# A change to a kernel

A Trainium2 kernel in raw Bass. Each change is traced through the code before it is run; then its result is given, and at the end why.

## The inputs

From the reference program:

~~~python
D_MODEL = 1024
BATCH = 1
SEQ = 512
DEPTH = 2
DEC_BATCH = 1
DEC_SEQ = 32
PAST_LEN = 1024
CHUNK = 64
N_EVEN = (DEPTH + 1) // 2
N_ODD = DEPTH // 2
D_A = D_MODEL // 2
D_B = D_MODEL // 2
CONV_A_WIDTH = 31
POOL_WINDOWS = (2, 4, 8, 16)
N_POOL_GROUPS = len(POOL_WINDOWS)
D_POOL_GROUP = D_B // N_POOL_GROUPS
POOL_BUF = max(POOL_WINDOWS) - 1
D_IN_EVEN = 2 * D_A + D_B
D_C = D_MODEL
CONV_C_WIDTH = 3
PEER_HEADS = 8
PEER_NKEYS = 128
PEER_EXPERTS = PEER_NKEYS * PEER_NKEYS
PEER_TOPK = 16
PEER_DQ = 256
PEER_DHALF = PEER_DQ // 2
PEER_BLOCK = 128
N_MOD = 6
EPS = 1e-6
kernel_name = 'hybrid_conv_pool_peer_stream_step'
~~~

The reference program's inputs, by name, type and shape:

~~~text
x_prompt: float32 [1, 512, 1024]
x_sample: float32 [1, 32, 1024]
state_conv_a: float32 [1, 1, 30, 512]
state_pool_b: float32 [1, 1, 15, 512]
state_conv_c: float32 [1, 1, 2, 1024]
c_prompt: float32 [1, 1024]
c_sample: float32 [1, 1024]
norm_mix_g: float32 [2, 1024]
norm_ffn_g: float32 [2, 1024]
w_ada: float32 [2, 1024, 6144]
b_ada: float32 [2, 6144]
w_in_even: float32 [1, 1024, 1536]
dw_a: float32 [1, 31, 512]
db_a: float32 [1, 512]
ln_a_g: float32 [1, 512]
ln_a_b: float32 [1, 512]
w_pool: float32 [1, 4, 128, 128]
pool_scale: float32 [1, 512]
w_out_even: float32 [1, 1024, 1024]
w_in_odd: float32 [1, 1024, 3072]
dw_c: float32 [1, 3, 1024]
w_out_odd: float32 [1, 1024, 1024]
peer_wq: float32 [2, 1024, 2048]
peer_k1: float32 [2, 8, 128, 128]
peer_k2: float32 [2, 8, 128, 128]
peer_u: float32 [2, 16384, 1024]
peer_v: float32 [2, 16384, 1024]
final_g: float32 [1024]
~~~

## The kernel

This version passes the check below. Parts that the changes do not touch are left out, as marked.

~~~python
from contextlib import ExitStack, contextmanager
import numpy as np
import concourse.bass as bass
from concourse import mybir
ALU = mybir.AluOpType
ACT = mybir.ActivationFunctionType
AX = mybir.AxisListType
F32 = mybir.dt.float32
F16 = mybir.dt.float16
U32 = mybir.dt.uint32
P = 128
D = 1024
KD = D // P
LAYERS = 2
NP_, NS_ = 512, 32
T = NP_ + NS_
# ... lines 17 to 19 left out
KA = DA // P
# ... lines 21 to 23 left out
HEADS, NKEYS, TOPK = 8, 128, 16
# ... lines 25 to 29 left out
PAIRS = 4
U_SCALE, W_SCALE = 32.0, 16.0
GROUPS = NKEYS // 4
BODIES = GROUPS // 2
AHEAD = GROUPS
SUB = 8
# ... lines 36 to 47 stand in the diff
EARLY = 4
FIRST_SLOTS = (0, 2, 1, 3)
# ... lines 50 to 57 left out
ODD_ORDER = (2, 3, 4, 5, 0, 1)
EA_PAD, EB_PAD, EC_PAD = WA - 1, PB, WC - 1
EA_W, EB_W, EC_W = T + 2 * EA_PAD, T + 2 * EB_PAD, T + 2 * EC_PAD
# ... lines 61 to 71 left out
    def at(self, ahead=0):
# ... lines 73 to 92 left out
class Walk:
# ... lines 94 to 97 left out
        (self.act if reader == "act" else self.dve).n += n
        return self.use.n - 1
# ... lines 100 to 111 stand in the diff
    for tile in ROUTE:
        for i in range(SPAN[tile]):
            for j in range(4):
                block[m, j] = n
# ... lines 116 to 133 left out
TURN_NO = {_t: ROUTE.index(_t) + 1 for _t in ROUTE}
# ... lines 135 to 147 left out
def place(u):
    return PAIR_OF[u]
# ... lines 150 to 166 left out
FIRST_USES = POOL_AT + KA + 1
def _schedule():
    use = act = 0
    pairs = [u % (PAIRS - 1) for u in range(FIRST_USES)]
# ... lines 171 to 197 left out
def build(nc, xT, vectors, state_a, state_b, state_c, w_pool, keys, whole_w, split_w, U, V,
          out_y, out_ap, out_as, out_bp, out_bs, out_cp, out_cs, gates_dram, act_dram, x_dram):
    with ExitStack() as ctx:
        def sb(name, shape, dt=F32):
            return ctx.enter_context(nc.sbuf_tensor(name, shape, dt))
        def sem(name):
            return ctx.enter_context(nc.semaphore(name))
        X = sb("X", [P, KD, T])
        H = sb("H", [P, KD, T])
        ACCF = sb("ACC", [P, KD * T])
        ACC = ACCF[:, :].rearrange("p (k t) -> p k t", k=KD)
# ... lines 209 to 214 left out
        ident = sb("ident", [P, P])
        iota = sb("iota", [P, TOPK])
        pairs = sb("pairs", [P, P, 2], F16)
        mod = sb("mod", [P, LAYERS, 6 * KD, 2])
        scale = sb("scale", [P, LAYERS, 2, KD, 2])
        stat = sb("stat", [P, 3, T])
# ... lines 221 to 227 stand in the diff
            v = arena[:, at:at + n]
            if dt is not F32:
                v = v.bitcast(dt)
            names = "abcd"[:len(shape)]
            if len(shape) > 1:
                sizes = {k: s for k, s in zip(names, shape)}
                v = v.rearrange(f"p ({' '.join(names)}) -> p {' '.join(names)}", **sizes)
            return v
# ... lines 236 to 244 left out
        EA = part(0, KA, EA_W)
        EB = part(2416, KA, EB_W)
        CONV = part(4712, KA, EB_W)
# ... lines 248 to 250 left out
        PT = part(12448, 2, KA, EB_W)
        ada_at = [part(7008, SLOT), part(12448, SLOT), ring[:, 1, :], ring[:, 3, :],
                  H[:, :, :].rearrange("p k t -> p (k t)")[:, 0:SLOT], ring[:, 1, :], ring[:, 0, :]]
        taps = [home[:, i * P:(i + 1) * P] for home, n in (
            (part(17040, 8 * P), 8), (early[:, 1464:1464 + 4 * P], 4), (part(11104, 2 * P), 2), (taps_home, 2)) for i in range(n)]
        BG = part(0, KD, T)
# ... lines 257 to 268 stand in the diff
        ZT = part(8704 + QBUF * T, 4, NKEYS)
        QS = part(8704 + QBUF * T + 4 * NKEYS, NQ, NS_)
        V16 = arena[:, 14848:15872].rearrange("p (t h j k) -> p t h j k", t=4, h=HEADS, j=2)
        V5 = part(15872, 2, 2, TOPK)
# ... lines 273 to 289 left out
        GG = small[:, 400:528].rearrange("p (h k) -> p h k", h=HEADS)
        P8 = small[:, 528:656].bitcast(U32).rearrange("p (h k) -> p h k", h=HEADS)
        KEYS = small[:, 656:912].rearrange("p (j n) -> p j n", j=2)
        stage = ACCF[:, 0:4096].rearrange("p (s g t e) -> p s g t e", s=2, g=BODIES, t=BATCH)
        HM = [a.bitcast(F16).rearrange("p (s k t) -> p s k t", s=2, k=KD) for a in (ACCF[:, :], part(8768, KD * T))]
        X16 = X[:, :, :].rearrange("p k t -> p (k t)").bitcast(F16).rearrange("p (k n) -> p k n", k=KD)
        def h16(k, h, s):
# ... lines 297 to 305 stand in the diff
        vec_in, x_in, state_in, pool_in, keys_in = (sem(x) for x in "vec_in x_in state_in pool_in keys_in".split())
        mm_done = sem("mm_done")
        act_read = sem("act_read")
        dve_read = sem("dve_read")
        consts_made, pads_made, c_in = sem("consts_made"), sem("pads_made"), sem("c_in")
        ada_in = [sem(f"ada_in{i}") for i in range(7)]
        early_high, early_split = sem("early_high"), sem("early_split")
        rows_done, rows_read, turn_done, turn_read = (sem(x) for x in "rows_done rows_read turn_done turn_read".split())
        pooled, z_made, z_high = sem("pooled"), sem("z_made"), sem("z_high")
        c_sigmoid, cact_ready, mod_ready = sem("c_sigmoid"), sem("cact_ready"), sem("mod_ready")
        sq_ready, std_ready, xn_ready, h_ready = (sem(x) for x in "sq_ready std_ready xn_ready h_ready".split())
        glu_ready, conv_ready, centered, ln_sig, z_ready = (
            sem(x) for x in "glu_ready conv_ready centered ln_sig z_ready".split())
        shifted, exped, gates_ready = sem("shifted"), sem("exped"), sem("gates_ready")
        hot_ready, keys_found = sem("hot_ready"), sem("keys_found")
        g_written = [sem(f"g_written{i}") for i in range(2)]
        raw_in = [sem(f"raw_in{i}") for i in range(2)]
        high_made = [sem(f"high_made{i}") for i in range(2)]
        split = [sem(f"split{i}") for i in range(2)]
        act_stored = [sem(f"act_stored{i}") for i in range(2)]
        act_in = [sem(f"act_in{i}") for i in range(2)]
        x_stored, x_back = sem("x_stored"), sem("x_back")
        hm_high, hm_split = sem("hm_high"), sem("hm_split")
        h_high, h_split, wf_ready, w_high = sem("h_high"), sem("h_split"), sem("wf_ready"), sem("w_high")
# ... lines 330 to 336 stand in the diff
        g_in, w_ready = sem("g_in"), sem("w_ready")
        dve_step, pool_step, y_ready, y_out, state_out = (sem(x) for x in "dve_step pool_step y_ready y_out state_out".split())
        SEG = ((0, NP_, 0), (NP_, T, 1))
        mod_at = {"sh1": 0, "sc1": 1, "g1": 2, "sh2": 3, "sc2": 4, "g2": 5}
        CONSTS = 5
        MID = NP_ // 2
        COLS = (slice(0, MID), slice(MID, T))
        HALF_SEG = (((0, MID, 0),), ((MID, NP_, 0), (NP_, T, 1)))
        PASSES = ((0, 0), (0, 1), (1, 0))
        def ps(u, n=T):
            return PS[:, place(u), 0:n]
        def ps_row(u):
            return PS[:, place(u), AT_PS:AT_PS + T]
# ... lines 350 to 356 stand in the diff
            def load_ada(s):
                i, before = ada_buffer(s)
                if before is not None:
                    sp.wait_ge(rows_done, before + 1)
                sp.dma_start(ada_at[i], whole_w[s]).then_inc(ada_in[i], 16)
            def load_raw(lane, src, n):
                if n is not None:
                    sp.wait_ge(split[lane], n)
                sp.dma_start(raw[lane], src).then_inc(raw_in[lane], 16)
            def group_of(source, l, group):
                return source[l, group] if isinstance(group, int) else \
                    source[l, bass.ds(group, 1)].rearrange("o p n -> (o p) n")
# ... lines 369 to 375 stand in the diff
                        if n == 2:
                            load_raw(0, split_w[0], None)
                        load_ada(s)
                    sp.wait_ge(rows_done, FIRST_SLOTS.index(1) + 1)
# ... lines 380 to 383 left out
                    sp.wait_ge(hm_split, KD)
                    load_ada(EARLY + 2)
                    sp.wait_ge(split[1], 1)
# ... lines 387 to 401 left out
                else:
                    for i in range(IN_SLOTS[1] + 4):
                        if i < IN_SLOTS[1]:
                            src = split_w[7 + ODD_ORDER[i]]
                        elif i < IN_SLOTS[1] + 2:
                            src = whole_w[2 * ADA_SLOTS + 2 + i - IN_SLOTS[1]]
                        else:
                            src = split_w[7 + i - 2]
                        load_raw(i % 2, src, BEFORE[0][i % 2] + GROUPS + i // 2)
                    q_slot = 7 + IN_SLOTS[1] + 2
                sp.dma_start(keyT[:, :, :], keys[l]).then_inc(keys_in, 16)
                for h in range(2):
                    sp.wait_ge(dve_read, RESIDUAL[l][h])
                    sp.dma_start(x_dram.rearrange("p (k t) -> p k t", k=KD)[:, :, COLS[h]], X[:, :, COLS[h]]).then_inc(x_stored, 16)
                for lane in range(2):
# ... lines 417 to 422 stand in the diff
                    load_raw(lane, ahead_of, BEFORE[l][lane] + m // 2 + 1)
                def store_act(m):
                    sp.wait_ge(act_read, U_ACT[l] + BLOCK_AT[m, 3] + 1)
                    sp.dma_start(act_dram[:, m, :], ahead[:, m % 2, :, :].rearrange("p j t -> p (j t)")).then_inc(
                        act_stored[m % 2], 16)
# ... lines 428 to 434 stand in the diff
                    for i in range(SPAN[tile]):
                        u_turn(m)
# ... lines 437 to 442 left out
                for m in range(GROUPS - 2, GROUPS):
                    u_turn(m)
                    if m == GROUPS - 2:
                        for s in range(2):
                            sp.wait_ge(g_written[s], 16 * (l + 1) * NBATCH // 2)
# ... lines 448 to 457 stand in the diff
                sp.wait_ge(mm_done, U_USE[l] + U_USES)
                sp.dma_start(X[:, :, :].rearrange("p k t -> p (k t)"), x_dram).then_inc(x_back, 16)
                def next_g(body):
# ... lines 461 to 479 stand in the diff
                v_turn(BODIES - 2)
            for h in range(2):
                for i in range(4):
                    sp.wait_ge(y_ready, KD * h + 2 * i + 2)
                    sp.dma_start(out_y[:, 2 * i:2 * i + 2, COLS[h]], H[:, 2 * i:2 * i + 2, COLS[h]]).then_inc(y_out, 16)
            sp.wait_ge(y_out, 16 * 8)
            sp.wait_ge(state_out, 16 * 6)
        @block.tensor
        def _(pe):
# ... lines 489 to 503 left out
            def project(u, i, h, ks, start, stop, ready=None):
                for k in ks:
                    if ready is not None:
                        ready(k)
                    for c in range(2):
                        at = k * 512 + (2 * i + c) % 4 * P
                        for n, (pw, ph) in enumerate(PASSES):
                            mm = pe.matmul(ps_pair(u, h)[:, c, :], parts[i // 2][:, pw, at:at + P], Z16[:, ph, k, COLS[h]],
# ... lines 512 to 602 left out
            def queries(l):
# ... lines 604 to 607 left out
                for c in range(4, NQ):
# ... lines 609 to 612 left out
                    for k in range(KD):
                        for n, (pw, ph) in enumerate(PASSES):
                            for half in range(2):
                                mm = pe.matmul(ps_row(u)[:, COLS[half]], parts[lane][:, pw, k * 512 + c % 4 * P:k * 512 + (c % 4 + 1) * P],
# ... lines 617 to 622 left out
            def scores(l, c):
                u = begin("act")
                pe.wait_ge(act_read, Q_ACT[l] + QUERY_AT[c] + 1)
                for t in range(4):
                    mm = pe.matmul(PS[:, place(u), t * P:(t + 1) * P], QT[:, c % QBUF, t * P:(t + 1) * P], keyT[:, c, :],
                                   start=True, stop=True)
                mm.then_inc(mm_done, 1)
            def sample_scores(l):
                u = begin("act")
                pe.wait_ge(act_read, Q_ACT[l] + QUERY_AT[NQ - 1] + 1)
                for x in range(4):
                    for g in range(4):
                        c, at = 4 * g + x, g * NS_
# ... lines 636 to 647 stand in the diff
                for k in range(KD):
                    for n, (pu, ph) in enumerate(PASSES):
                        for half in range(2):
# ... lines 651 to 663 stand in the diff
                    b, e = 4 * half + i // 2, i % 2
                    for n in range(2):
                        mm = pe.matmul(ps(u, 1024)[:, i * P:(i + 1) * P], E2[:, buf, b, :, e], G1[:, buf, n, b, :, e],
                                       start=(n == 0), stop=(n == 1))
                mm.then_inc(mm_done, 1)
            def expert_chunk(lane, grp, c, halves, first=False, last=False):
                i = c // 2
                for j in range(4):
                    if c == 0 and 0 in halves:
                        pe.wait_ge(w_ready, wts.at(j + 1))
# ... lines 674 to 680 stand in the diff
            def v_group(lane, first=False):
                pe.wait_ge(split[lane], lanes[lane].at(1))
                for c in range(KD):
                    mm = expert_chunk(lane, lane, c, range(2), first)
                mm.then_inc(v_done, 1)
                wts.n += 4
                lanes[lane].n += 1
            def last_v_group(l):
                split_ready(1)
                def pair(i, h):
                    u = w.take("dve")
                    for c in range(2):
                        mm = expert_chunk(1, 1, 2 * i + c, (h,), last=True)
                    mm.then_inc(mm_done, 1)
                    last[place(u)] = ("dve", w.dve.at())
                for i in range(4):
# ... lines 697 to 703 stand in the diff
                    half_sums(2 * l + 1, 1, begin("dve"))
                wts.n += 4
            for l in range(LAYERS):
                if l == 0:
# ... lines 708 to 712 left out
                    column_sums(begin("dve"), H, range(KD), KD, sq_ready, 1).then_inc(mm_done, 1)
# ... lines 714 to 759 left out
                    for n, k in enumerate((0, 1, 3, 2)):
# ... lines 761 to 764 left out
                        for a, b, s in SEG:
                            mm = pe.matmul(ps(u_sum)[:, a:b], ones[:, :], CONV[:, k, a + s * EA_PAD:b + s * EA_PAD],
# ... lines 767 to 781 left out
                else:
# ... lines 783 to 788 left out
                    for i in range(4):
                        if i % 2 == 0:
                            split_ready(i // 2)
                        project(begin("dve"), i, 0, range(KD), True, True,
                                lambda k: pe.wait_ge(z_ready, KA + k + 1)).then_inc(mm_done, 1)
# ... lines 794 to 796 left out
                for tile in ROUTE:
                    for i in range(SPAN[tile]):
                        lane = m % 2
                        pe.wait_ge(split[lane], lanes[lane].at(1))
# ... lines 801 to 807 stand in the diff
                                gate_step((FIRST_BATCH[tile] + s // 2) % 2, s % 2)
                        lanes[lane].n += 1
                        m += 1
                for m in range(GROUPS - 2, GROUPS):
                    lane = m % 2
                    pe.wait_ge(split[lane], lanes[lane].at(1))
# ... lines 814 to 823 left out
        def _(act):
            w, lanes, cast = Walk(), (Count(), Count()), Count()
            def next_use():
                act.wait_ge(mm_done, w.use.at(1))
                return w.take("act")
# ... lines 829 to 899 left out
            for l in range(LAYERS):
# ... lines 901 to 1052 left out
                act.copy(S5, PS[:, place(u), 0:512].rearrange("p (x n) -> p x n", x=4)).then_inc(act_read, 1)
                def gelu(dst):
                    u = next_use()
                    act.activation(dst, ps_row(u), ACT.Gelu_apprx_tanh,
                                   scale=1.0 / U_SCALE).then_inc(act_read, 1)
                def room(m):
# ... lines 1059 to 1065 stand in the diff
                    act.activation(GT, ps(u)[:, 2 * P:3 * P], ACT.Copy, scale=W_SCALE).then_inc(act_read, 1)
                def take_gates(n, half):
# ... lines 1068 to 1071 left out
                    act.copy(stage[:, n % 2, :, SUB * half:SUB * (half + 1), :],
                             ps(u, 1024).rearrange("p (t g e) -> p g t e", t=SUB, e=8)).then_inc(act_read, 1)
                m = 0
                for tile in ROUTE:
                    for i in range(SPAN[tile]):
                        room(m)
# ... lines 1078 to 1084 stand in the diff
                            for s in gate_steps(tile, i, j):
                                take_gates(FIRST_BATCH[tile] + s // 2, s % 2)
# ... lines 1087 to 1129 left out
        def _(pool):
            steps = 0
            def link(ins):
                nonlocal steps
                steps += 1
                ins.then_inc(pool_step, 1)
                pool.wait_ge(pool_step, steps)
# ... lines 1137 to 1151 left out
            for l in range(LAYERS):
                if l:
                    pool.wait_ge(w_ready, NKEYS + 2)
                    pool.memset(EC[:, :, 0:EC_PAD], 0.0).then_inc(pads_made, 1)
                    pool.dma_start(EC[:, :, EC_PAD + NP_:2 * EC_PAD + NP_], state_c).then_inc(c_in, 16)
# ... lines 1157 to 1176 stand in the diff
            carried = [0]
            def next_use():
                dve.wait_ge(mm_done, w.use.at(1))
                return w.take("dve")
            def link(ins):
                ins.then_inc(dve_step, 1)
                step.n += 1
                settle(dve_step, step.at())
# ... lines 1185 to 1196 left out
            def half_inverse_root(norm, h, meanwhile=None):
                t, u = COLS[h], next_use()
                dve.tensor_scalar(stat[:, 0, t], ps_pair(u, h)[:, 0, :], 1.0 / D, EPS, ALU.mult, ALU.add).then_inc(dve_read, 1)
                if meanwhile is not None:
                    meanwhile()
                dve.wait_ge(half_root, 2 * norm + h + 1)
                link(dve.tensor_tensor(stat[:, 1, t], stat[:, 0, t], stat[:, 2, t], ALU.mult))
                link(dve.tensor_tensor(stat[:, 1, t], stat[:, 1, t], stat[:, 2, t], ALU.mult))
                link(dve.tensor_scalar(stat[:, 1, t], stat[:, 1, t], -0.5, 1.5, ALU.mult, ALU.add))
                link(dve.tensor_tensor(stat[:, 2, t], stat[:, 1, t], stat[:, 2, t], ALU.mult))
            def half_norm(norm, h, dst, meanwhile=None):
                half_inverse_root(norm, h, meanwhile)
                t, made = COLS[h], (2 * norm + h) * KD
                for k in range(KD):
                    dve.tensor_tensor(H[:, k, t], X[:, k, t], stat[:, 2, t], ALU.mult).then_inc(half_xn, 1)
                if norm % 2 == 0:
                    dve.wait_ge(x_stored, 16 * (norm + h + 1))
                for k in range(KD):
                    dve.wait_ge(half_mod, made + k + 1)
                    dve.tensor_copy(dst(0, k), H[:, k, t]).then_inc(h_high, 1)
                    dve.wait_ge(h_high, made + k + 1)
                    dve.tensor_tensor(dst(1, k), H[:, k, t], dst(0, k), ALU.subtract).then_inc(h_split, 1)
# ... lines 1219 to 1263 left out
            for l in range(LAYERS):
# ... lines 1265 to 1501 left out
                    if c % 4 == 3:
                        low(c // 4 % 2, U_SCALE)
# ... lines 1504 to 1512 stand in the diff
                def candidates(best, n):
                    link(dve.tensor_tensor(CAND[:, 0:n, :].rearrange("p h (a b) -> p h a b", a=TOPK),
                                           best[:, :, 0, :].unsqueeze(3).to_broadcast(shape(n)),
                                           best[:, :, 1, :].unsqueeze(2).to_broadcast(shape(n)), ALU.add))
# ... lines 1517 to 1544 left out
                def normalize(tile, n):
                    dve.wait_ge(exped, l * len(ROUTE) + TURN_NO[tile])
                    link(dve.tensor_reduce(ZS[:, 0:n], GG[:, 0:n, :], AX.X, ALU.add))
                    link(dve.reciprocal(RZ[:, 0:n], ZS[:, 0:n]))
# ... lines 1549 to 1557 stand in the diff
                    link(dve.tensor_copy(ROW_I, by_1))
                    link(dve.tensor_scalar(ROW_I, ROW_I, 2, None, ALU.logical_shift_right))
                    link(dve.tensor_copy(PART_A, ROW_I))
                    link(dve.scalar_tensor_tensor(out=PART_A, in0=PART_A, scalar=508.0, in1=by_1, op0=ALU.mult, op1=ALU.add))
                    link(dve.scalar_tensor_tensor(out=PART_A, in0=by_2, scalar=4.0, in1=PART_A, op0=ALU.mult, op1=ALU.add))
# ... lines 1563 to 1584 stand in the diff
                    one.then_inc(dve_step, 1)
                    step.n += 1
# ... lines 1587 to 1591 left out
                for tile in ROUTE:
# ... lines 1593 to 1595 left out
                    for i in range(SPAN[tile]):
# ... lines 1597 to 1600 left out
                            link(pick(0, n))
                        if i == (0 if tile == SAMPLE else 2):
# ... lines 1603 to 1623 stand in the diff
                        m += 1
# ... lines 1625 to 1631 stand in the diff
                def weights_low(group):
                    grp = group % 2
                    for j in range(4):
                        wf.n += 1
                        dve.wait_ge(w_high, wf.at())
                        dve.tensor_tensor(WT[:, grp, 1, j, :], AB[:, grp, j, :], WT[:, grp, 0, j, :], ALU.subtract).then_inc(
                            w_ready, 1)
                def final(ks, h):
                    for k in ks:
                        dve.scalar_tensor_tensor(out=H[:, k, COLS[h]], in0=X[:, k, COLS[h]], scalar=vecs("final_g")[:, k:k + 1],
# ... lines 1642 to 1682 stand in the diff
                    expert_pair(i, 0)
                if not last:
                    low(0, U_SCALE)
                for i in range(2, 4):
                    expert_pair(i, 0)
# ... lines 1688 to 1696 stand in the diff
                    final(range(2), 0)
                expert_pair(3, 1)
                if last:
                    final(range(2, KD), 0)
                dve.wait_ge(dve_read, w.dve.at())
            half_inverse_root(3, 1)
            final(range(KD), 1)
def kernel(**inputs):
# ... lines 1705 to 1731 left out
    split = [slots(w) for w in (x["w_in_even"][0], x["peer_wq"][0], x["w_in_odd"][0], x["peer_wq"][1])]
# ... lines 1733 to 1762 left out
~~~

## The check

Each version is built for the chip and then run in the instruction-level simulator with its race detector on. The run must end, and the outputs must be finite and agree with the reference within bounds. A version can fail by a data race, a semaphore race, a deadlock, NaN or inf, wrong values, a read of memory that it has not written, or a refusal by the build. The simulator fills memory that was never written with NaN and refuses most reads of bytes that still belong to an earlier tile.

## Change 1, to the kernel above

~~~diff
--- before.py
+++ after.py
@@ -36,12 +36,17 @@
 BATCH = 2 * SUB
 QBUF = 4
 SAMPLE = 4
-ROUTE = (SAMPLE, 0, 1, 2, 3)
-SPAN = {SAMPLE: 2, 0: 7, 1: 7, 2: 7, 3: 7}
-PICKS = NS_ * HEADS * TOPK // P
-V_HOMES = 4
-SUMS_FROM, SUMS_BY = 8, 2
-TILE_BATCHES = {t: 0 if t == SAMPLE else P // BATCH for t in ROUTE}
+OWN_TILE = 3
+ROUTE = (SAMPLE, OWN_TILE, 0, 1, 2)
+SPAN = {SAMPLE: 4, OWN_TILE: 5, 0: 7, 1: 7, 2: 7}
+OWN = 96
+OWN_AT = OWN_TILE * P
+OWN_SEG = slice(OWN_AT, OWN_AT + OWN)
+DENSE = T - OWN
+PICKS = HEADS * TOPK
+BLOCK = 4
+V_HOMES = 8
+TILE_BATCHES = {t: (NS_ if t == SAMPLE else P - OWN if t == OWN_TILE else P) // BATCH for t in ROUTE}
 NBATCH = sum(TILE_BATCHES.values())
 ADA_SLOTS, IN_SLOTS, OUT_SLOTS, Q_SLOTS = 12, (3, 6), 2, 4
 BEFORE = ((5, 4), (5 + GROUPS + 6, 4 + GROUPS + 6))
@@ -100,12 +105,18 @@
     def steps(self, act=0, dve=0):
         return (self.use, act + dve), (self.act, act), (self.dve, dve)
 def turn_group(tile):
-    return None if tile == SAMPLE else SPAN[tile] - 3
+    if TILE_BATCHES[tile] == 0:
+        return None
+    return SPAN[tile] - (3 if TILE_BATCHES[tile] == P // BATCH else 2)
 def gate_steps(tile, i, j):
-    if tile == SAMPLE:
-        return range(0)
+    if TILE_BATCHES[tile] < P // BATCH:
+        return range(j, j + 1) if TILE_BATCHES[tile] and i == SPAN[tile] - 1 else range(0)
     first = i - (SPAN[tile] - 2)
     return range(8 * first + 2 * j, 8 * first + 2 * j + 2) if first >= 0 else range(0)
+def dense_at(tile, b):
+    if tile == SAMPLE:
+        return NP_ - OWN + b * BATCH
+    return tile * P + b * BATCH
 def _u_phase():
     n = m = 0
     block, gate, turned = {}, {}, {}
@@ -221,7 +232,7 @@
         carrier = sb("carrier", [P, 4])
         arena = sb("arena", [P, 18176])
         taps_home = sb("taps", [P, 2 * P])
-        spare_home = sb("fold", [P, NS_])
+        spare_home = sb("which", [P, 1])
         def part(at, *shape, dt=F32):
             n = int(np.prod(shape))
             assert at + n <= 18176, at + n
@@ -257,12 +268,11 @@
         EC = part(4352, KD, EC_W)
         YO = part(13120, KD, EC_W)
         YS = early[:, 0:D]
-        v_home = [ACCF[:, i * D:(i + 1) * D] for i in range(V_HOMES)]
-        own = taps_home[:, :].rearrange("p (a n) -> p a n", a=8)
-        OWN_ACT, OWN_GATE, OWN_W, PART_A, PART_B = (own[:, i, :] for i in range(5))
-        ACT_I, ROW_I = own[:, 5, :].bitcast(U32), own[:, 6, :].bitcast(U32)
-        WHICH = own[:, 7, 0:1]
-        FOLD = spare_home[:, :]
+        v_home = [home[:, i * D:(i + 1) * D] for home in (ACCF, H[:, :, :].rearrange("p k t -> p (k t)"))
+                  for i in range(V_HOMES // 2)]
+        OWN_GATE, OWN_ACT, OWN_W = part(17408, PICKS), part(17536, PICKS), part(17664, PICKS)
+        ACT_I, ROW_I = part(17792, PICKS, dt=U32), part(17920, PICKS, dt=U32)
+        WHICH = spare_home[:, 0:1]
         S = part(0, 4, NQ, NKEYS)
         S5 = part(8192, 4, NKEYS)
         QT = part(8704, QBUF, T)
@@ -297,9 +307,10 @@
             at = NP_ * h + WIDTHS[h] * s
             return X16[:, k, at:at + WIDTHS[h]]
         ahead = H[:, :, :].rearrange("p (a j) t -> p a j t", a=2)
-        AB = part(0, 2, 4, NP_)
-        GB = arena[:, 4096:4096 + 2 * NP_ * 8]
-        WT = part(12288, 2 * 4 * NP_).bitcast(F16).rearrange("p (g s j t) -> p g s j t", g=2, s=2, j=4)
+        AB = part(0, 2, 4, DENSE)
+        GB = arena[:, 4096:4096 + 2 * DENSE * 8]
+        WT = part(12288, 2 * 4 * DENSE).bitcast(F16).rearrange("p (g s j t) -> p g s j t", g=2, s=2, j=4)
+        PART_A = part(6656, PICKS)
         raw = [ring[:, i, :] for i in range(2)]
         parts = [ring[:, 2 + i, :].bitcast(F16).rearrange("p (s n) -> p s n", s=2) for i in range(2)]
         PS = ctx.enter_context(nc.psum_tensor("PS", [P, PAIRS, 1024], F32))
@@ -330,7 +341,8 @@
         half_sq, half_root, half_xn, half_mod = (sem(x) for x in "half_sq half_root half_xn half_mod".split())
         squares_added = sem("squares_added")
         v_done = sem("v_done")
-        rows_found, own_in, sums_done, fold_made = (sem(x) for x in "rows_found own_in sums_done fold_made".split())
+        rows_found, sums_done = (sem(x) for x in "rows_found sums_done".split())
+        own_in = [sem(f"own_in{i}") for i in range(4)]
         v_in = [sem(f"v_in{i}") for i in range(V_HOMES)]
         spare = sb("spare", [P, 1])
         taps_made = sem("taps_made")
@@ -350,7 +362,8 @@
         def ps_pair(u, h):
             return PS[:, place(u), :].rearrange("p (b c) -> p b c", b=2)[:, :, 0:WIDTHS[h]]
         def ps_expert(i, h):
-            return PS[:, 2 * h + i // 2, 512 * (i % 2):512 * (i % 2) + 512].rearrange("p (b c) -> p b c", b=2)
+            n = (MID, DENSE - MID)[h]
+            return PS[:, 2 * h + i // 2, 512 * (i % 2):512 * (i % 2) + 2 * n].rearrange("p (b c) -> p b c", b=2)
         block = ctx.enter_context(nc.Block())
         @block.sync
         def _(sp):
@@ -369,7 +382,7 @@
             sp.dma_start(vec[:, :], vectors).then_inc(vec_in, 16)
             sp.dma_start(X[:, :, :], xT).then_inc(x_in, 16)
             view = gates_dram.rearrange("p g t e -> g p (t e)")
-            of_prompt = act_dram.rearrange("p m (j t) -> p m j t", j=4)
+            of_token = act_dram.rearrange("p m (j t) -> p m j t", j=4)
             for l in range(LAYERS):
                 if l == 0:
                     for n, s in enumerate(FIRST_SLOTS):
@@ -417,6 +430,11 @@
                     load_raw(lane, split_w[q_slot + lane], BEFORE[l][lane] - 1)
                 for lane in range(2):
                     load_raw(lane, U[l, lane], BEFORE[l][lane])
+                def load_act(lane, src):
+                    for at, to in ((0, OWN_AT), (OWN_SEG.stop, T)):
+                        n = to - at
+                        dst = 0 if at == 0 else OWN_AT
+                        sp.dma_start(AB[:, lane, :, dst:dst + n], src[:, :, at:to]).then_inc(act_in[lane], 16)
                 def u_turn(m):
                     lane = m % 2
                     ahead_of = U[l, m + 2] if m + 2 < GROUPS else V[l, m + 2 - GROUPS]
@@ -428,7 +446,7 @@
                 def spill(tile, b):
                     n = FIRST_BATCH[tile] + b
                     sp.wait_ge(act_read, U_ACT[l] + GATE_AT[tile, 2 * b + 1] + 1)
-                    sp.dma_start(gates_dram[:, :, tile * P + b * BATCH:tile * P + (b + 1) * BATCH, :],
+                    sp.dma_start(gates_dram[:, :, dense_at(tile, b):dense_at(tile, b) + BATCH, :],
                                  stage[:, n % 2, :, :, :]).then_inc(g_written[n % 2], 16)
                 m = 0
                 for tile in ROUTE:
@@ -448,10 +466,10 @@
                         for k in range(2):
                             if k:
                                 sp.wait_ge(g_in, 16 * (l * BODIES + k))
-                            sp.dma_start(GB[:, k * NP_ * 8:(k + 1) * NP_ * 8], view[k][:, 0:NP_ * 8]).then_inc(g_in, 16)
+                            sp.dma_start(GB[:, k * DENSE * 8:(k + 1) * DENSE * 8], view[k][:, 0:DENSE * 8]).then_inc(g_in, 16)
                         for k in range(2):
                             sp.wait_ge(act_stored[k], 16 * (l * BODIES + 1))
-                            sp.dma_start(AB[:, k, :, :], of_prompt[:, k, :, 0:NP_]).then_inc(act_in[k], 16)
+                            load_act(k, of_token[:, k, :, :])
                     store_act(m)
                 for lane in range(2):
                     sp.wait_ge(act_stored[lane], 16 * (l + 1) * BODIES)
@@ -461,19 +479,18 @@
                     sp.wait_ge(w_ready, body * 8 + (l * NKEYS + 10))
                     sp.wait_ge(g_in, body * 16 + 16 * (l * BODIES + 2))
                     if isinstance(body, int):
-                        dst, src = GB[:, (body % 2) * NP_ * 8:(body % 2 + 1) * NP_ * 8], view[body + 2][:, 0:NP_ * 8]
+                        dst, src = GB[:, (body % 2) * DENSE * 8:(body % 2 + 1) * DENSE * 8], view[body + 2][:, 0:DENSE * 8]
                     else:
-                        dst = GB[:, bass.ds((body % 2) * (NP_ * 8), NP_ * 8)]
-                        src = view[bass.ds(body + 2, 1)].rearrange("o p n -> (o p) n")[:, 0:NP_ * 8]
+                        dst = GB[:, bass.ds((body % 2) * (DENSE * 8), DENSE * 8)]
+                        src = view[bass.ds(body + 2, 1)].rearrange("o p n -> (o p) n")[:, 0:DENSE * 8]
                     sp.dma_start(dst, src).then_inc(g_in, 16)
                 def v_turn(body):
                     for lane in range(2):
                         group = body * 2 + (2 + lane)
                         load_raw(lane, group_of(V, l, group), body + (BEFORE[l][lane] + BODIES + 1))
                         sp.wait_ge(w_ready, body * 8 + (l * NKEYS + 4 * lane + 4 + 2))
-                        src = of_prompt[:, group, :, 0:NP_] if isinstance(group, int) else \
-                            of_prompt[:, bass.ds(group, 1), :, :].rearrange("p o j t -> p (o j) t")[:, :, 0:NP_]
-                        sp.dma_start(AB[:, lane, :, :], src).then_inc(act_in[lane], 16)
+                        load_act(lane, of_token[:, group, :, :] if isinstance(group, int) else
+                                 of_token[:, bass.ds(group, 1), :, :].rearrange("p o j t -> p (o j) t"))
                 with sp.Fori(0, BODIES - 2) as body:
                     v_turn(body)
                     next_g(body)
@@ -636,12 +653,12 @@
                         mm = pe.matmul(PS[at:at + NS_, place(u), x * NKEYS:(x + 1) * NKEYS], QS[:, c, :], keyT[:, c, :],
                                        start=True, stop=True)
                 mm.then_inc(mm_done, 1)
-            def fold_samples(l):
+            def own_to_columns(l):
                 u = begin("dve")
-                pe.wait_ge(fold_made, 1)
                 pe.wait_ge(sums_done, PICKS * (l + 1))
                 for k in range(KD):
-                    mm = pe.matmul(ps(u)[:, k * NS_:(k + 1) * NS_], YS[:, k * P:(k + 1) * P], FOLD, start=True, stop=True)
+                    mm = pe.matmul(ps(u, D)[:, k * P:k * P + OWN], YS[0:OWN, k * P:(k + 1) * P], ident[0:OWN, 0:OWN],
+                                   start=True, stop=True)
                 mm.then_inc(mm_done, 1)
             def u_block(lane, j):
                 u = begin("act")
@@ -651,13 +668,23 @@
                             mm = pe.matmul(ps_row(u)[:, COLS[half]], parts[lane][:, pu, k * 512 + j * P:k * 512 + (j + 1) * P],
                                            h16(k, half, ph), start=(k == n == 0), stop=(k == KD - 1 and n == 2))
                 mm.then_inc(mm_done, 1)
-            def turn_picks(n):
+            def turn_picks(n, sample):
                 u = begin("act")
                 pe.wait_ge(keys_found, n)
                 pe.wait_ge(gates_ready, n)
-                for j in range(2):
-                    pe.transpose(ps(u)[:, j * P:(j + 1) * P], KEYS[:, j, :], ident[:, :])
-                pe.transpose(ps(u)[:, 2 * P:3 * P], GG.rearrange("p h k -> p (h k)"), ident[:, :]).then_inc(mm_done, 1)
+                if sample:
+                    for g in range(4):
+                        at = g * NS_
+                        for j in range(2):
+                            pe.matmul(PS[at:at + NS_, place(u), j * P:j * P + NS_], KEYS[:, j, 0:NS_], ident[:, at:at + NS_],
+                                      start=True, stop=True)
+                        mm = pe.matmul(PS[at:at + NS_, place(u), 2 * P:2 * P + NS_], GG[:, 0:2, :].rearrange("p h k -> p (h k)"),
+                                       ident[:, at:at + NS_], start=True, stop=True)
+                else:
+                    for j in range(2):
+                        pe.transpose(ps(u)[:, j * P:(j + 1) * P], KEYS[:, j, :], ident[:, :])
+                    mm = pe.transpose(ps(u)[:, 2 * P:3 * P], GG.rearrange("p h k -> p (h k)"), ident[:, :])
+                mm.then_inc(mm_done, 1)
             def gate_step(buf, half):
                 u = begin("act")
                 for i in range(SUB):
@@ -674,7 +701,7 @@
                     for n, (pv, pw) in enumerate(PASSES):
                         for h in halves:
                             mm = pe.matmul(ps_expert(i, h)[:, c % 2, :], parts[lane][:, pv, j * D + c * P:j * D + (c + 1) * P],
-                                           WT[:, grp, pw, j, h * MID:(h + 1) * MID],
+                                           WT[:, grp, pw, j, (0, MID)[h]:(MID, DENSE)[h]],
                                            start=(first and c % 2 == 0 and j == n == 0), stop=(last and j == 3 and n == 2),
                                            skip_group_check=True)
                 return mm
@@ -697,7 +724,7 @@
                     pair(i, 0)
                 pair(0, 1)
                 half_sums(2 * l + 1, 0, begin("dve"))
-                fold_samples(l)
+                own_to_columns(l)
                 for i in range(1, 4):
                     pair(i, 1)
                 if l + 1 == LAYERS:
@@ -801,7 +828,7 @@
                         for j in range(4):
                             u_block(lane, j)
                             if j == 0 and i == turn_group(tile):
-                                turn_picks(l * len(ROUTE) + TURN_NO[tile])
+                                turn_picks(l * len(ROUTE) + TURN_NO[tile], tile == SAMPLE)
                             for s in gate_steps(tile, i, j):
                                 if s % 2 == 0:
                                     pe.wait_ge(hot_ready, l * NBATCH + FIRST_BATCH[tile] + s // 2 + 1)
@@ -1059,7 +1086,7 @@
                     stored = l * BODIES + m // 2
                     if stored:
                         act.wait_ge(act_stored[m % 2], 16 * stored)
-                def take_picks(n):
+                def take_picks():
                     u = next_use()
                     act.copy(IT, ps(u, 2 * P).rearrange("p (j t) -> p j t", j=2))
                     act.activation(GS[:, 0, :], ps(u)[:, 2 * P:3 * P], ACT.Copy, scale=W_SCALE)
@@ -1078,7 +1105,7 @@
                         for j in range(4):
                             gelu(ahead[:, m % 2, j, :])
                             if j == 0 and i == turn_group(tile):
-                                take_picks(tile)
+                                take_picks()
                             if (i, j) == ((1, 0) if tile == SAMPLE else (2, 1)):
                                 act.wait_ge(shifted, l * len(ROUTE) + TURN_NO[tile])
                                 act.activation(GG, GG, ACT.Exp).then_inc(exped, 1)
@@ -1157,20 +1184,28 @@
                 pool.wait_ge(rows_found, l + 1)
                 for s in range(2):
                     pool.wait_ge(g_written[s], 16 * (l + 1) * NBATCH // 2)
-                def gather_rows(i):
+                def gather_row(i):
+                    home = i % V_HOMES
                     if i >= V_HOMES:
                         pool.wait_ge(sums_done, PICKS * l + i - V_HOMES + 1)
-                    pool.indirect_dma_start(v_home[i % V_HOMES], None, V.rearrange("l g p (j n) -> (l g p j) n", j=4),
-                                            bass.IndirectOffsetOnAxis(ap=ROW_I[:, i:i + 1], axis=0)).then_inc(v_in[i % V_HOMES], 16)
-                for i in range(V_HOMES):
-                    gather_rows(i)
+                    pool.indirect_dma_start(v_home[home][0:OWN, :], None, V.rearrange("l g p (j n) -> (l g p j) n", j=4),
+                                            bass.IndirectOffsetOnAxis(ap=ROW_I[0:OWN, i:i + 1], axis=0)).then_inc(v_in[home], 16)
+                def gather_act(i):
+                    pool.indirect_dma_start(OWN_ACT[0:OWN, i:i + 1], None, act_dram.rearrange("p m (n o) -> (p m n) o", o=1),
+                                            bass.IndirectOffsetOnAxis(ap=ACT_I[0:OWN, i:i + 1], axis=0)).then_inc(own_in[i // BLOCK % 4], 16)
+                for i in range(V_HOMES // 2):
+                    gather_row(i)
                 for lane in range(2):
                     pool.wait_ge(act_stored[lane], 16 * (l + 1) * BODIES)
-                for i in range(PICKS):
-                    pool.indirect_dma_start(OWN_ACT[:, i:i + 1], None, act_dram.rearrange("p m (n o) -> (p m n) o", o=1),
-                                            bass.IndirectOffsetOnAxis(ap=ACT_I[:, i:i + 1], axis=0)).then_inc(own_in, 16)
-                for i in range(V_HOMES, PICKS):
-                    gather_rows(i)
+                for i in range(2 * BLOCK):
+                    gather_act(i)
+                for i in range(V_HOMES // 2, V_HOMES):
+                    gather_row(i)
+                for n in range(2, PICKS // BLOCK):
+                    for i in range(BLOCK * n, BLOCK * (n + 1)):
+                        gather_act(i)
+                    for i in range(BLOCK * n, BLOCK * (n + 1)):
+                        gather_row(i)
         @block.vector
         def _(dve):
             w, step, lanes, wf = Walk(), Count(), (Count(), Count()), Count()
@@ -1504,9 +1539,9 @@
                 dve.wait_ge(act_read, q_done + 2 * NQ + 1)
                 link(find(lambda x: V5[:, x // 2, x % 2, :], lambda x: I5[:, x // 2, x % 2, :], lambda x: S5[:, x, :], 4))
                 if l == 0:
-                    link(dve.tensor_reduce(FOLD, ident[:, :].rearrange("p (g t) -> p t g", g=4), AX.X, ALU.add))
-                    link(dve.tensor_tensor(PART_A, FOLD, pairs[:, 0:NS_, 0], ALU.mult))
-                    dve.tensor_reduce(WHICH, PART_A, AX.X, ALU.add).then_inc(fold_made, 1)
+                    link(dve.tensor_tensor(taps_home[:, 0:P], ident[:, :], pairs[:, :, 0], ALU.mult))
+                    link(dve.tensor_reduce(WHICH, taps_home[:, 0:P], AX.X, ALU.add))
+                    link(dve.tensor_scalar(WHICH, WHICH, float(OWN_AT), None, ALU.add))
                 u_base = w.use.n
                 def shape(n):
                     return [P, n, TOPK, TOPK]
@@ -1549,9 +1584,8 @@
                     dve.tensor_tensor(GG[:, 0:n, :], GG[:, 0:n, :], RZ[:, 0:n].unsqueeze(2).to_broadcast([P, n, TOPK]),
                                       ALU.mult).then_inc(gates_ready, 1)
                 def rows_of_picks():
-                    by_1, by_2 = KEYS[:, 0, 0:PICKS], KEYS[:, 1, 0:PICKS]
+                    by_1, by_2 = KEYS[:, 0, :], KEYS[:, 1, :]
                     link(dve.tensor_scalar(PART_A, by_1, float(T), WHICH, ALU.mult, ALU.add))
-                    link(dve.tensor_scalar(PART_A, PART_A, float(NP_), None, ALU.add))
                     link(dve.scalar_tensor_tensor(out=PART_A, in0=by_2, scalar=float(AHEAD * 4 * T), in1=PART_A,
                                                   op0=ALU.mult, op1=ALU.add))
                     link(dve.tensor_copy(ACT_I, PART_A))
@@ -1563,22 +1597,31 @@
                     link(dve.tensor_scalar(PART_A, PART_A, float(l * NKEYS * NKEYS), None, ALU.add))
                     dve.tensor_copy(ROW_I, PART_A).then_inc(rows_found, 1)
                 def own_sum(i):
-                    home, by = v_home[i % V_HOMES], OWN_W[:, i:i + 1]
-                    dve.wait_ge(v_in[i % V_HOMES], 16 * (l * (PICKS // V_HOMES) + i // V_HOMES + 1))
+                    home = i % V_HOMES
+                    rows, by = v_home[home][0:OWN, :], OWN_W[0:OWN, i:i + 1]
+                    dve.wait_ge(v_in[home], 16 * (l * (PICKS // V_HOMES) + i // V_HOMES + 1))
                     if i:
                         dve.wait_ge(sums_done, PICKS * l + i)
-                        ins = dve.scalar_tensor_tensor(out=YS, in0=home, scalar=by, in1=YS, op0=ALU.mult, op1=ALU.add)
+                        ins = dve.scalar_tensor_tensor(out=YS[0:OWN, :], in0=rows, scalar=by, in1=YS[0:OWN, :],
+                                                       op0=ALU.mult, op1=ALU.add)
                     else:
-                        ins = dve.tensor_scalar(YS, home, by, None, ALU.mult)
+                        ins = dve.tensor_scalar(YS[0:OWN, :], rows, by, None, ALU.mult)
                     ins.then_inc(sums_done, 1)
+                def own_block(n):
+                    at = slice(BLOCK * n, BLOCK * (n + 1))
+                    dve.wait_ge(own_in[n % 4], 16 * BLOCK * (l * (PICKS // BLOCK // 4) + n // 4 + 1))
+                    link(dve.tensor_tensor(OWN_W[0:OWN, at], OWN_ACT[0:OWN, at], OWN_GATE[0:OWN, at], ALU.mult))
+                    for i in range(BLOCK * n, BLOCK * (n + 1)):
+                        own_sum(i)
                 def hot(tile, b):
                     n = FIRST_BATCH[tile] + b
                     if n >= 2:
                         before = [(t, n - 2 - FIRST_BATCH[t]) for t in ROUTE if 0 <= n - 2 - FIRST_BATCH[t] < TILE_BATCHES[t]][0]
                         dve.wait_ge(mm_done, u_base + GATE_AT[before[0], 2 * before[1] + 1] + 1)
                     buf = n % 2
+                    at = b * BATCH + (OWN if tile == OWN_TILE else 0)
                     def of(values):
-                        return values[:, b * BATCH:(b + 1) * BATCH].rearrange("p (b e) -> p b e", e=2).unsqueeze(2).to_broadcast(
+                        return values[:, at:at + BATCH].rearrange("p (b e) -> p b e", e=2).unsqueeze(2).to_broadcast(
                             [P, SUB, P, 2])
                     row = pairs[:, :, :].unsqueeze(1).to_broadcast([P, SUB, P, 2])
                     one = dve.tensor_tensor(G1[:, buf, 1, :, :, :], row, of(IT[:, 0, :]), ALU.is_equal)
@@ -1603,21 +1646,20 @@
                             pick(1, n).then_inc(keys_found, 1)
                         if i == (1 if tile == SAMPLE else 2):
                             normalize(tile, n)
-                        if tile == SAMPLE and i == 0:
-                            dve.wait_ge(keys_found, l * len(ROUTE) + 1)
+                        if tile == OWN_TILE and i == 2:
+                            dve.wait_ge(keys_found, l * len(ROUTE) + TURN_NO[tile])
                             rows_of_picks()
-                        if tile == SAMPLE and i == 1:
-                            dve.wait_ge(gates_ready, l * len(ROUTE) + 1)
-                            link(dve.tensor_scalar(OWN_GATE, GG[:, 0:2, :].rearrange("p h k -> p (h k)"), W_SCALE, None, ALU.mult))
+                            dve.wait_ge(gates_ready, l * len(ROUTE) + TURN_NO[tile])
+                            link(dve.tensor_scalar(OWN_GATE, GG[:, :, :].rearrange("p h k -> p (h k)"), W_SCALE, None, ALU.mult))
                         if i == turn_group(tile):
                             dve.wait_ge(act_read, q_done + 2 * NQ + 1 + TURN_AT[tile] + 1)
                             link(dve.tensor_tensor(GS[:, 1, :], GT, GS[:, 0, :], ALU.subtract))
                             hot(tile, 0)
                             hot(tile, 1)
-                        if tile != SAMPLE and i == turn_group(tile) + 1:
+                        if TILE_BATCHES[tile] == 8 and i == turn_group(tile) + 1:
                             for b in range(2, 6):
                                 hot(tile, b)
-                        if tile != SAMPLE and i == turn_group(tile) + 2:
+                        if TILE_BATCHES[tile] == 8 and i == turn_group(tile) + 2:
                             for b in range(6, 8):
                                 hot(tile, b)
                         low(m % 2, U_SCALE)
@@ -1625,7 +1667,7 @@
                 w.take("act", U_USES)
                 def weigh(group):
                     grp = group % 2
-                    gates = GB[:, (group // 2 % 2) * NP_ * 8:(group // 2 % 2 + 1) * NP_ * 8].rearrange("p (t e) -> p t e", e=8)
+                    gates = GB[:, (group // 2 % 2) * DENSE * 8:(group // 2 % 2 + 1) * DENSE * 8].rearrange("p (t e) -> p t e", e=8)
                     for j in range(4):
                         a = AB[:, grp, j, :]
                         dve.tensor_tensor(a, a, gates[:, :, 4 * grp + j], ALU.mult).then_inc(wf_ready, 1)
@@ -1642,41 +1684,44 @@
                                                  in1=stat[:, 2, COLS[h]], op0=ALU.mult, op1=ALU.mult).then_inc(y_ready, 1)
                 def expert_pair(i, h):
                     next_use()
+                    pieces = ((0, MID, 0),) if h == 0 else ((MID, OWN_AT, 0),) + (
+                        ((OWN_SEG.stop, NP_, 0),) if OWN_SEG.stop < NP_ else ()) + ((NP_, T, 1),)
                     for c in range(2):
-                        k, t = 2 * i + c, slice(h * MID, (h + 1) * MID)
-                        ins = dve.scalar_tensor_tensor(out=X[:, k, t], in0=ps_expert(i, h)[:, c, :],
+                        k = 2 * i + c
+                        for a, b, s in pieces:
+                            at = a - h * MID - (OWN if a >= OWN_SEG.stop else 0)
+                            ins = dve.scalar_tensor_tensor(out=X[:, k, a:b], in0=ps_expert(i, h)[:, c, at:at + b - a],
+                                                           scalar=mod[:, l, mod_at["g2"] * KD + k, s:s + 1],
+                                                           in1=X[:, k, a:b], op0=ALU.mult, op1=ALU.add)
+                    ins.then_inc(dve_read, 1)
+                def own_back():
+                    v = ps(next_use(), D).rearrange("p (k t) -> p k t", k=KD)
+                    for k in range(KD):
+                        ins = dve.scalar_tensor_tensor(out=X[:, k, OWN_SEG], in0=v[:, k, 0:OWN],
                                                        scalar=mod[:, l, mod_at["g2"] * KD + k, 0:1],
-                                                       in1=X[:, k, t], op0=ALU.mult, op1=ALU.add)
+                                                       in1=X[:, k, OWN_SEG], op0=ALU.mult, op1=ALU.add)
                     ins.then_inc(dve_read, 1)
-                def samples_back():
-                    v = ps(next_use(), KD * NS_).rearrange("p (k t) -> p k t", k=KD)
-                    at = mod_at["g2"] * KD
-                    own_y = YS[:, 0:KD * NS_].rearrange("p (k t) -> p k t", k=KD)
-                    link(dve.tensor_tensor(own_y, v, mod[:, l, at:at + KD, 1:2].to_broadcast([P, KD, NS_]), ALU.mult))
-                    dve.tensor_tensor(X[:, :, NP_:T], X[:, :, NP_:T], own_y, ALU.add).then_inc(dve_read, 1)
                 def final(ks, h):
                     for k in ks:
                         dve.scalar_tensor_tensor(out=H[:, k, COLS[h]], in0=X[:, k, COLS[h]], scalar=vecs("final_g")[:, k:k + 1],
                                                  in1=stat[:, 2, COLS[h]], op0=ALU.mult, op1=ALU.mult).then_inc(y_ready, 1)
-                dve.wait_ge(act_in[0], 16 * (l * BODIES + 1))
+                dve.wait_ge(act_in[0], 32 * (l * BODIES + 1))
                 dve.wait_ge(g_in, 16 * (l * BODIES + 1))
                 weigh(0)
                 low(0, 1.0)
                 weights_low(0)
+                block = 0
                 for g in range(1, GROUPS):
-                    dve.wait_ge(act_in[g % 2], 16 * (l * BODIES + g // 2 + 1))
+                    dve.wait_ge(act_in[g % 2], 32 * (l * BODIES + g // 2 + 1))
                     dve.wait_ge(g_in, 16 * (l * BODIES + g // 2 + 1))
                     if g > 1:
                         dve.wait_ge(v_done, (GROUPS - 1) * l + g - 1)
                     weigh(g)
                     low(g % 2, 1.0)
                     weights_low(g)
-                    if g == SUMS_FROM:
-                        dve.wait_ge(own_in, 16 * PICKS * (l + 1))
-                        link(dve.tensor_tensor(OWN_W, OWN_ACT, OWN_GATE, ALU.mult))
-                    if SUMS_FROM <= g < SUMS_FROM + PICKS // SUMS_BY:
-                        for d in range(SUMS_BY):
-                            own_sum(SUMS_BY * (g - SUMS_FROM) + d)
+                    while block < (g - 1) * PICKS // (BLOCK * (GROUPS - 2)):
+                        own_block(block)
+                        block += 1
                 last = l + 1 == LAYERS
                 dve.wait_ge(x_back, 16 * (l + 1))
                 for i in range(2):
@@ -1688,9 +1733,9 @@
                 expert_pair(0, 1)
                 dve.wait_ge(dve_read, w.dve.at() - 1)
                 if last:
-                    half_inverse_root(3, 0, samples_back)
+                    half_inverse_root(3, 0, own_back)
                 else:
-                    half_norm(1, 0, lambda s, k: HM[1][:, s, k, COLS[0]], samples_back)
+                    half_norm(1, 0, lambda s, k: HM[1][:, s, k, COLS[0]], own_back)
                 for i in range(1, 3):
                     expert_pair(i, 1)
                 if last:
~~~

### Trace

1. Hunks in order.
   - Constants: ROUTE becomes (4,3,0,1,2), spans 4,5,7,7,7, OWN=96, DENSE=448, PICKS=128, V_HOMES=8.
   - `turn_group`, `gate_steps`, `dense_at`: batches for SAMPLE and tile 3.
   - Buffers: WHICH in `spare_home`; OWN_* and index tiles at arena 17408 to 18048; four v homes in H; AB, GB, WT shrunk; PART_A at 6656.
   - Semaphores: `own_in` becomes four, `fold_made` goes.
   - `ps_expert` widths.
   - sync: `load_act` with two DMAs per lane; spill address; GB strides.
   - PE: `own_to_columns`, sample form of `turn_picks`, WT slice.
   - ACT: `take_picks` loses its argument.
   - Pool: interleaved gathers on 96 partitions.
   - DVE: WHICH, `rows_of_picks`, `own_block`, `hot` offset, `expert_pair` pieces, `own_back`, 32 per `act_in` step.

2. Group and batch counts. Spans sum to 4+5+21=30=GROUPS-2, as before (2+28). TILE_BATCHES is 2,2,8,8,8, so NBATCH=28, 14 per stage parity; `16 * (l + 1) * NBATCH // 2` is 224 in layer 0, matching 14 DMAs of 16. SAMPLE turns at i=2 and gates at i=3 with s=j=0..3, two batches of two halves. Tile 3 turns at 3, gates at 4. Tiles 0 to 2 turn at 4 and gate at 5 and 6. `_u_phase` and the pair schedule are partly left out; nothing printed contradicts these counts.

3. Dense columns. Tiles 0 to 2 fill 0..383; tile 3 writes 384 and 400, 16 each; SAMPLE writes 416 and 432. The union is 0..447, exactly what `view[...][:, 0:DENSE * 8]` reads. `load_act` copies tokens 0..383 to 0..383 and 480..543 to 384..447, the same order. `hot` reads columns 96+b*16 for tile 3, tokens 480..511. The three mappings agree.

4. Does the sample turn give the right layout? `sample_scores` puts heads 2g,2g+1 of token t on partition 32g+t. The matmul of `KEYS[:, j, 0:NS_]` with `ident[:, at:at + NS_]` gives out[m,n]=KEYS[at+n,j,m], stored at partition 32g+m: pick 32g+m, token n. GG uses the same order. Output start partitions 0,32,64,96 are legal column tiles.

5. ACT then copies the whole of `ps(u, 2 * P)`, while only columns 0..31 of each block were written in this use. Are the rest unwritten? `scores` has earlier written columns 0..511 with 16 uses, and the initial places cycle over three pairs; `sample_scores` follows. The Trainium skill's PSUM page says a first matmul clears bits but keeps data, and of the blocks that `scores` writes, ACT already reads elements whose bits a later start in the same bank cleared. The stale values are old scores or sums; `hot` uses at most columns 0..31 for SAMPLE. They are harmless if finite in the cast; nothing printed makes them large. The exact pair at that use lies in left-out lines.

6. Reuse of KEYS and GG: at the turn DVE waits for `act_read` of TURN_AT before going on, so the next tile's picks come after PE and ACT are done. In tile 3 at i=2 the order is pick, normalize, the wait on `keys_found` and then the reads of KEYS, the wait on `gates_ready` and then the read of GG. Exp is at (2,1), inside the span of 5.

7. Indices. WHICH is sum of ident*n = p, plus 384: tokens 384..479 on partitions 0..95. ACT_I = by_2*32*4*544 + by_1*544 + token, the flat (p m n) index; it stays near 8.9M, below 2^24, hence exact. ROW_I = 508m+by_1+4*by_2 = 512m+4p+j. WHICH is linked before use. The scratch `taps_home[:, 0:P]` is the old own area of the same stage.

8. Memory overlaps. ROW_I ends at 18048 of 18176. AB ends at 3584, GB at 11264, WT at 15872; OWN_* clears them all. YO reaches 17504 and meets OWN_GATE, but YO belongs to layer 1's mixing: layer 0's OWN_GATE reads are finished by then and layer 1's write is later. PART_A at 6656 lies in S and later GB; its DVE work precedes tile 3's `hot`, its gate matmuls, their `g_written`, and then the GB load. Tiles at lines 273 to 289 (CAND among them) are left out, so their distance from 17408 and 6656 cannot be checked.

9. H as gather home. `ahead` lives in H. Pool issues rows 0..3 into ACCF after all `g_written` (stage is free), and rows 4..7 only after both `act_stored` reach 256(l+1). DVE later overwrites H in `half_norm` or `final`, after every sum. The block bound at g=2 is 128//120=1, at g=16 is 16, at g=31 is 32: all blocks finish in the loop.

10. Gather semaphores. `own_in[n%4]` takes 4 DMAs, 64 per block; the wait is 64*(8l+n//4+1). Can block 4 fill block 0's count? Before `gather_act(16)` Pool has issued row 15, which waited for sums_done 128l+8, so blocks 0 and 1 are consumed. For block n the preceding row 4n-1 waits for 4n-8 sums, so block n-4 is consumed. `v_in` has one row in flight per home: row i waits for sum i-8. Home counts are 16 per layer, matching `PICKS // V_HOMES`. No cycle: row 8 needs sum 0, which needs row 0 and act block 0, both issued earlier.

11. `act_in` rises by 32 per group: DVE waits 32*(16l+g//2+1), and the next pair on that lane is issued only after `w_ready` shows the previous group weighed. Both DMAs must land to meet the value. No partial count suffices.

12. PSUM at the end. MID=256, so expert halves are 256 and 192 columns, two chunks using 512 or 384 of a 512-column bank. Pieces for h=1: 256..384 at 0, 480..512 at 128, 512..544 at 160, ending at 192. `own_to_columns` now writes both banks of its pair, where the fold wrote one. Is the second bank live? h=0 experts used pairs 0 and 1, all four banks already issued; `begin("dve")` waits for the latest reader of the pair, and DVE reads in order. Pair 2 still has bank 1 accumulating, so a place of 2 would corrupt it; the placement is in left-out lines. Pairs 0 and 1 are the ones wholly finished at that point, and `half_sums` also needs both banks in such a pair.

13. `own_back` reads v[:,k,0:96], just the written columns, and updates X 384..479, disjoint from all pieces, with prompt modulation 0. The use order is half_sums and then own on both PE and DVE. PE waits for all sums before reading YS rows 0..95. Operands start at partition 0, hence no quadrant mismatch.

14. No printed fault is found. The riskiest new access is the two-bank write in `own_to_columns`, closed by `begin("dve")` if its pair is 0 or 1; next are the gathers into H, closed by the `act_stored` wait. What remains is left-out aliasing around 17408 and the stale PSUM columns. The forecast is a pass.

Verdict before the run: it passes the check (chance of passing: 73 in 100).

### Result

The version passed the check. It also gave the right result on a Trainium2 chip.

## Why change 1 passed

A near version failed with a semaphore race:

~~~text
SemaphoreRace: DVE (I-27354) waits for semaphore $171 own_in >= 64, which can be met by Pool (I-23960) (incremented it to 16), Pool (I-23963) (incremented it to 32), Pool (I-23966) (incremented it to 48), Pool (I-23969) (incremented it to 64) and also by Pool (I-23996) (incremented it to 144), Pool (I-23999) (incremented it to 160), Pool (I-24002) (incremented it to 176), Pool (I-24005) (incremented it to 192): on hardware the wait may pass after either.
~~~

From that version to this one:

~~~diff
--- before.py
+++ after.py
@@ -342,5 +342,6 @@
         squares_added = sem("squares_added")
         v_done = sem("v_done")
-        rows_found, own_in, sums_done = (sem(x) for x in "rows_found own_in sums_done".split())
+        rows_found, sums_done = (sem(x) for x in "rows_found sums_done".split())
+        own_in = [sem(f"own_in{i}") for i in range(4)]
         v_in = [sem(f"v_in{i}") for i in range(V_HOMES)]
         spare = sb("spare", [P, 1])
@@ -1192,5 +1193,5 @@
                 def gather_act(i):
                     pool.indirect_dma_start(OWN_ACT[0:OWN, i:i + 1], None, act_dram.rearrange("p m (n o) -> (p m n) o", o=1),
-                                            bass.IndirectOffsetOnAxis(ap=ACT_I[0:OWN, i:i + 1], axis=0)).then_inc(own_in, 16)
+                                            bass.IndirectOffsetOnAxis(ap=ACT_I[0:OWN, i:i + 1], axis=0)).then_inc(own_in[i // BLOCK % 4], 16)
                 for i in range(V_HOMES // 2):
                     gather_row(i)
@@ -1609,5 +1610,5 @@
                 def own_block(n):
                     at = slice(BLOCK * n, BLOCK * (n + 1))
-                    dve.wait_ge(own_in, 16 * (PICKS * l + BLOCK * (n + 1)))
+                    dve.wait_ge(own_in[n % 4], 16 * BLOCK * (l * (PICKS // BLOCK // 4) + n // 4 + 1))
                     link(dve.tensor_tensor(OWN_W[0:OWN, at], OWN_ACT[0:OWN, at], OWN_GATE[0:OWN, at], ALU.mult))
                     for i in range(BLOCK * n, BLOCK * (n + 1)):
~~~

The easiest place to break is the activation gathers, which Pool runs several blocks ahead of DVE. Gathers 0 to 7 and then 8 to 11 are issued before `gather_row(8)`, the first one that waits for a sum. Blocks 0, 1 and 2 can therefore all be in flight.

The near version had one `own_in` and waited in block 0 for 64. Gathers 0 to 3 raise it to 64. The message says that the increments to 144 through 192, which by count are gathers 8 to 11 of block 2, can meet the same wait. The Trainium skill's DMA page gives the rule: two DMAs in flight that share a semaphore can fill each other's count.

The passing version uses `own_in[i // BLOCK % 4]` and waits for `16 * BLOCK * (l * (PICKS // BLOCK // 4) + n // 4 + 1)`. Block 4 is the next to use semaphore 0. It is issued after row 15, which passed `pool.wait_ge(sums_done, PICKS * l + i - V_HOMES + 1)` at 8 in layer 0, so blocks 0 and 1 are already summed. In general row 4n-1 waits for 4n-8 sums, so blocks up to n-3 are consumed before block n starts. Four semaphores cover the three blocks that can be open.

The trace in hindsight. The forecast was right. Step 10 decided it: it asked whether block 4 can fill block 0's count, and closed that with row 15's wait for 8 sums, which recounts correctly.

Step 12 is false in "`half_sums` also needs both banks in such a pair": the printed reader takes `ps_pair(u, h)[:, 0, :]`, one 512-column bank, and the body of `half_sums` is left out.

Step 12's placement in pair 0 or 1 was a guess over left-out lines. Steps 2, 5 and 8 also leaned on unseen schedule, PSUM contents and aliasing. The pass and the correct chip result show no failure from these for the tested inputs. Step 14 ranked the bank write as riskiest, while the near version broke at the gathers of step 10.

To carry over. When a change lets gathers be issued several blocks ahead of their consumer, count the blocks that can be in flight before the first wait on consumption. Check that no two of them share a completion semaphore unless the consumer waits only for their total or the later block's increments are ordered after the earlier block's, and that reuse of each is ordered after the consumer's wait or after the increments which that wait counts.
